# A change to a kernel

A Trainium2 kernel in raw Bass. Each change is traced through the code before it is run; then its result is given, and at the end why.

## The inputs

From the reference program:

~~~python
D_MODEL = 2048
BATCH = 1
SEQ = 256
DEPTH = 2
CHUNK = 64
N_MIXERS = 2
Q_BLOCK = 128
MLA_HEADS = 16
QK_NOPE = 128
QK_ROPE = 64
V_HEAD = 128
Q_LORA = 512
KV_LORA = 512
ROPE_THETA = 10000.0
MLA_QK = QK_NOPE + QK_ROPE
MLA_WIDTH = MLA_HEADS * V_HEAD
MLA_IN = Q_LORA + KV_LORA + QK_ROPE + MLA_WIDTH
ML_HEADS = 8
ML_QK = 128
ML_V = 256
ML_QK_WIDTH = ML_HEADS * ML_QK
ML_WIDTH = ML_HEADS * ML_V
CONV_W = 4
ML_IN = 2 * ML_QK_WIDTH + 2 * ML_WIDTH + 2 * ML_HEADS + ML_WIDTH
ALPHA = (2 * DEPTH) ** 0.25
BETA = (8 * DEPTH) ** -0.25
EPS = 1e-6
DEPTH_2 = 1
HEAD_DIM = 64
N_MIXERS_2 = 4
GROUP_WIDTH = D_MODEL // N_MIXERS_2
N_HEADS = GROUP_WIDTH // HEAD_DIM
NSA_KV_HEADS = 2
NSA_GQA = N_HEADS // NSA_KV_HEADS
CMP_LEN = 32
CMP_STRIDE = 16
SLC_LEN = 64
SLC_TOP = 16
WINDOW = 512
FORCE_BONUS = 1.0e3
N_BUCKETS = 32
MAX_DISTANCE = 1024
CONV_W_2 = 3
CHUNK_2 = 128
D_FF = -(-8 * D_MODEL // (3 * 256)) * 256
NEG_INF = -1.0e30
A_Q_COLS = N_HEADS * HEAD_DIM
def setup_inputs(seed=0):
    out = dict(first_inputs(seed))
    for name, value in second_inputs(seed + 1).items():
        if name != "x":
            out[name + "_2"] = value
    return out
def setup_inputs(seed=0):
    import zlib
    import numpy as np
    out = dict(_drawn_inputs(seed))
    spreads = {}
    factors = {'mla_q_norm': 8.0,
     'mla_kv_norm': 8.0,
     'ml_conv_b': 8.0,
     'ml_head_norm': 8.0,
     'q_gain_2': 4.564,
     'k_gain_2': 6.325}
    for name, (base, spread) in spreads.items():
        noise = np.random.default_rng([zlib.crc32(name.encode()), seed]).standard_normal(out[name].shape)
        drawn = base * np.exp(spread * noise) if base else spread * noise
        out[name] = __import__('jax').numpy.asarray(drawn.astype(out[name].dtype))
    for name, factor in factors.items():
        out[name] = (out[name] * factor).astype(out[name].dtype)
    return out
~~~

## The kernel

This version passes the check below. Parts that the changes do not touch are left out, as marked.

~~~python
import itertools
from contextlib import ExitStack
import numpy as np
import concourse.bass as bass
from concourse import mybir
F32 = mybir.dt.float32
I32 = mybir.dt.int32
FR = mybir.dt.float32r
BF = mybir.dt.bfloat16
ALU = mybir.AluOpType
ACT = mybir.ActivationFunctionType
AX = mybir.AxisListType.X
T = 256
DM = 2048
NEG = -1.0e30
EPS = 1e-6
# ... lines 17 to 34 left out
def weight_tiles():
    tiles = []
    def t_blocks(src, blocks, rows, ko=0, row0=0):
        for b, k in tile_order(len(blocks), rows // 128, ko if isinstance(ko, tuple) else (ko,)):
            tiles.append((src, row0 + k * 128, blocks[b], "w"))
    def r(a, n):
        return list(range(a, a + n))
    t_blocks("mla_w_in", [r(128 * b, 128) for b in range(8)] + [r(1024, 64) * 2], DM, 7)
    t_blocks("mla_w_in", [r(1088 + 128 * b, 128) for b in range(16)], DM)
    for g in range(4):
        t_blocks("mla_w_qb", [[192 * (4 * g + i) + 128 + 32 * half + j for i in range(4) for j in range(32)]
                              for half in range(2)], 512)
        t_blocks("mla_w_qb", [r(192 * (4 * g + i), 128) for i in range(4)], 512)
        t_blocks("mla_w_kvb", [r(256 * (4 * g + i), 128) for i in range(4)], 512)
        t_blocks("mla_w_kvb", [[256 * (4 * g + i) + 128 + j for i in range(4) for j in range(128)]], 512)
    t_blocks("mla_w_out", [r(128 * b, 128) for b in range(16)], DM, 3)
# ... lines 51 to 58 stand in the diff
             [r(kv + 128 * i, 128) for i in (0, 1, 2, 4)], DM, (AHEAD, 4))
    t_blocks("w_in_2", [r(kv + 128 * 3, 128) + r(kv + 128 * 5, 128) + r(1280, 24)], DM)
    b0 = 1304
    c0 = b0 + 1536
    d0 = c0 + 1024
# ... lines 64 to 77 left out
    for half, n_groups in enumerate(FFN_GROUPS):
# ... lines 79 to 112 left out
NP = _n
# ... lines 114 to 160 left out
class Stage:
    def __init__(self, name, n, nk, by, ko=0, width=0, kb=(3, 5, 6, 7), pair=True, half=True, ahead=0,
                 norm=None, held=False):
        self.name, self.n, self.nk, self.by, self.width, self.kb = name, n, nk, by, width, kb
        self.groups = ko if isinstance(ko, tuple) else (ko,)
        self.ko, self.ahead, self.norm = sum(self.groups), ahead, norm
        self.pair = pair and not width
        self.half = half and self.pair
        self.held = held or norm is not None
class Plan:
# ... lines 171 to 175 left out
        for i, (hf, _) in enumerate(self.places):
# ... lines 177 to 181 left out
        self.steps, self.now = {}, None
# ... lines 183 to 187 left out
        self.bank_of, self.out_count, self.half_count = {}, {}, {}
        self.outs = {"dve": 0, "act": 0}
        self.big, self.turn, self.taken = [0, 1, 2], 0, set()
        self.half_closed, self.loads_wait = {}, {}
    def section(self, name):
        self.now = self.steps.setdefault(name, [])
    def say(self, what, n=0):
        self.now.append((what, n))
# ... lines 196 to 215 left out
    def tile(self, stage, n, k, what="tile"):
        i = self.n_tile
        self.n_tile += 1
        hf = self.places[i][0]
        self.los(DEFER)
        if self.kinds[hf] == "w" and self.split_no[hf] not in self.lo_done:
            self.los(0)
        self.of_tile.append((stage, n, k))
        self.say(what, i)
        if self.last_tile[hf] == i:
            self.closes.add(i)
            if self.kinds[hf] == "w":
                self.pe_done.add(self.split_no[hf])
            else:
                self.half_empty(hf)
            self.next_his()
        return i
# ... lines 233 to 237 left out
    def out(self, st, n, half=0):
        self.say(st.name + " out", 2 * n + half if st.width else n)
        if st.half:
            self.half_count[st.name, n] = len(self.half_count) + 1
        by = st.by if isinstance(st.by, str) else st.by[n % 2]
        self.outs[by] += 1
        self.out_count[st.name, n, half] = (by, self.outs[by])
        self.taken.discard(self.bank_of[st.name, n, half])
    def proj(self, st, pre=None, by_k=False):
# ... lines 247 to 273 left out
    def proj_tm(self, st, every=4, out=True):
        for at, (n, k) in enumerate(tile_order(st.n, st.nk, st.groups)):
            if k == 0:
                for half in range(2):
                    self.bank_of[st.name, n, half] = self.next_bank()
            i = self.tile(st, n, k)
            if k == st.nk - 1:
                self.closes.add(i)
                if out:
                    for half in range(2):
                        self.out(st, n, half)
            if at % st.nk % every == every - 1 or at % st.nk == st.nk - 1:
                yield
    def pipe(self, n, stages, filler=None, pieces=0, at=(0,), order=None, shares=None):
        shares = shares or [1] * (n + len(stages) - 1)
        slots, k, done = sum(shares) * len(at), 0, 0
        for step in range(n + len(stages) - 1):
            for s in order or range(len(stages) - 1, -1, -1):
                if s in at:
                    k += shares[step]
                    go(filler, pieces * k // slots - done)
                    done = pieces * k // slots
                what, s = (s[1], s[0]) if isinstance(s, tuple) else (None, s)
                if 0 <= step - s < n:
                    if what:
                        self.say(what, step - s)
                    elif callable(stages[s]):
                        stages[s](step - s)
                    else:
                        self.say(stages[s], step - s)
# ... lines 304 to 311 left out
def go(gen, n=None):
    while gen is not None and (n is None or n > 0):
        if next(gen, "end") == "end":
            return
        n = None if n is None else n - 1
def then(*gens):
    for g in gens:
        yield from g
IN_PARTS = 4
X_PIECES = [(0, 1), (1, 1), (2, 2), (4, 4), (8, 4), (12, 4)]
STAGES = {}
for _s in [Stage("c", 9, 16, "dve", 7, 0, (0, 1, 2, 3, 4, 5, 6)), Stage("z", 16, 16, "dve"),
           *(Stage(f"qr{g}", 2, 4, "act", pair=False) for g in range(4)),
           *(Stage(f"qn{g}", 4, 4, "act", pair=False) for g in range(4)),
# ... lines 326 to 332 stand in the diff
           Stage("cv", 1, 16, "act", 0, 512), Stage("b", 12, 16, "dve"), Stage("wo2", 16, 16, "dve", KO, 0, (0, 1, 2, 3), half=False),
           Stage("ff0", 2 * FFN_GROUPS[0], 16, ("act", "dve"), 2, 512), Stage("dn0", 4, 4 * FFN_GROUPS[0], "dve", 0, 512),
           Stage("ff1", 2 * FFN_GROUPS[1], 16, ("act", "dve"), 0, 512), Stage("dn1", 4, 4 * FFN_GROUPS[1], "dve", 0, 512)]:
    STAGES[_s.name] = _s
def plan():
    p = Plan()
    say, st = p.say, STAGES
# ... lines 340 to 343 left out
    p.big = [7, 0, 1, 2]
# ... lines 345 to 358 left out
    p.big, p.turn = [0, 1, 2], 1
    p.section("z")
    zp = p.proj(st["z"])
# ... lines 362 to 403 left out
        for half in range(2):
# ... lines 405 to 434 left out
        last, steps = f"wo{layer}", {1: ["ln table"], 4: ["ln sums"], 5: ["ln stats"], 6: ["ln root"]}
        for at in range(29):
# ... lines 437 to 450 left out
    p.big = [3, 6, 7]
    go(wo)
    p.section("conv")
    p.big, p.turn = [0, 1, 2, 4, 5, 3, 6, 7], 0
# ... lines 455 to 463 left out
    p.big = [5]
    say("conv taps", 8)
    go(p.proj(st["gates"]))
    p.big, p.turn = [0, 1, 2, 4], 0
# ... lines 468 to 472 left out
    go(vp, 1)
    say("gate exp")
    go(vp, 1)
    say("gate sums")
    go(vp, 2)
# ... lines 478 to 501 stand in the diff
    norm(1, p1)
    go(p1)
    p.big, p.turn = [0, 1, 2, 4], 0
    vs = p.proj_tm(st["vsw"], out=False)
    p.out(st["p1"], 2)
# ... lines 507 to 531 left out
    steps = {0: [("p1 out", 6)], 1: [("rs add", 3)], 2: [("p1 out", 7)], 3: ["rs sum"], 4: ["rs"],
             5: ["rs turn", ("vsw out", 0)], 6: ["band out", ("vsw out", 1)], 8: ["band in", ("p1 scale", 1)],
             10: [("p1 scale", 0)], 13: [("cmp in", 0)], 14: [("qk squares", 0)], 15: [("cmp in", 1)],
             17: [("cmp in", 2)], 18: [("qk rstd", 0)], 19: [("cmp in", 3)], 21: [("qk scaled", 0), ("qk squares", 1)],
             23: [("qk rstd", 1)], 25: [("qk scaled", 1), ("qk squares", 2)], 27: [("zeros", 2), ("qk rstd", 2)],
             29: [("qk scaled", 2)]}
    for at in range(31):
# ... lines 539 to 548 left out
    dv = p.proj_tm(st["dv"], 2)
# ... lines 550 to 562 left out
    p.big = [0, 1, 2]
# ... lines 564 to 570 left out
        steps = {2: "cz scores", 4: "cz exp", 6: "cz weights", 8: "cz turn"}
        for at, _ in enumerate(gating()):
# ... lines 573 to 584 left out
    def scale(upto):
# ... lines 586 to 589 left out
    def fill():
# ... lines 591 to 610 left out
        for what in ("gn square", "gn fold", None, None, "gn total"):
# ... lines 612 to 636 left out
    for _ in range(10):
# ... lines 638 to 641 left out
    p.big, p.turn = [last_b, 5, 7, 4, 3, 6, 5, 7, last_b, *(b for b in (0, 1, 2) if b != last_b), 4], 0
# ... lines 643 to 645 left out
    p.big, p.turn = [b for b in range(8) if b not in late and b != 4] + [b for b in late if b != 4], 0
# ... lines 647 to 655 left out
    for half, n_groups in enumerate(FFN_GROUPS):
# ... lines 657 to 673 left out
        dn, per = p.proj_tm(st[f"dn{half}"], 2, out=False), 2 * n_groups
# ... lines 675 to 687 left out
        self.eng, self.sem, self.n = eng, sem, 0
# ... lines 689 to 692 left out
def build(nc, dr, out):
    with ExitStack() as ctx:
        def sem(name):
            return ctx.enter_context(nc.semaphore(name))
        pe, dv, ac, sp = nc.tensor, nc.vector, nc.scalar, nc.sync
        pl = plan()
        top = [-(-nc.sbuf_base // LINE) * LINE]
        def sb(name, cols, dt=F32, at=None):
            if at is None:
                at = top[0]
                top[0] += -(-4 * cols // LINE) * LINE
            return nc.alloc_sbuf_tensor_at(name, [128, cols], dt, offset=at)
        pv = sb("pv", NP)
        cst = sb("cst", NC_)
        small = sb("small", 64)
        mu_acc = sb("mu_acc", 2 * T)
        mu, acc = mu_acc[:, 0:T], mu_acc[:, T:2 * T]
# ... lines 710 to 715 left out
        a0_ = top[0]
        assert (nc.sbuf_usable_end - a0_) // 4 >= 21504
        AR = sb("AR", 21504, at=a0_)
        QKN = sb("QKN", 8192, at=xp0)
        posi = sb("posi", T, I32, at=a0_ + 4 * 19456)
        def ar(o, n):
            return AR[:, o:o + n]
        def ar_r(name, o, n):
            return sb(name, n, FR, at=a0_ + 4 * o)
        bank = [ctx.enter_context(nc.psum_tensor(f"bank{i}", [128, 512], F32)) for i in range(8)]
        def blk(t, i, n=1):
            return t[:, i * T:(i + n) * T]
        def hi_of(t, k):
            return blk(t, 2 * k)
        def lo_of(t, k):
            return blk(t, 2 * k + 1)
# ... lines 732 to 737 left out
        def pcol(name, i, rows=slice(0, 128), n=1):
            o = PCOL[name][0] + i
            return pv[rows, o:o + n]
# ... lines 741 to 748 left out
        ones, ident = C("ones"), C("ident")
# ... lines 750 to 766 left out
        sc = float(192 ** -0.5)
        LN_D = [ar(0, 4096), ar(8192, 4096)]
# ... lines 769 to 772 left out
                    "mrs": SQ[:, 768:1024], "A": SQ[:, 1024:2048], "B": SQ[:, 2048:3072], "S": SQ[:, 3072:3584],
                    "Q": SQ[:, 3584:4096]}
        UP = [ar_r("UP", 8192, 32 * UW), XP]
        def ahead_of(layer, k, low):
            return UP[layer][:, (2 * k + low) * UW:(2 * k + low + 1) * UW]
# ... lines 778 to 801 stand in the diff
        WK = 14848
        U_, CV, sgw, sgb = ar(WK + 3872, 1024), ar(WK + 4896, 1024), ar(10752, 1024), mu_acc
        kcn, GX, GA, sqk, ge, rsP, rsT = (ar(WK + 6080, 16), ar(WK + 6224, 48), ar(WK + 6272, 48),
                                          ar(WK + 6320, 16), ar(WK + 6336, 32), ar(WK + 6368, 256), ar(WK + 6624, 2))
# ... lines 806 to 828 left out
        nm = [small[:, 8 * i:8 * i + 4] for i in range(4)]
# ... lines 830 to 848 left out
        def by_token(n, half):
            return XT[:, half * DM + 512 * n:half * DM + 512 * (n + 1)]
# ... lines 851 to 853 left out
        s_out = {"dve": sem("s_out_dve"), "act": sem("s_out_act")}
# ... lines 855 to 858 left out
        s_cst, s_rv, s_bt, s_e8, s_hot, s_sgu, s_fin = (
            sem(n) for n in ("s_cst", "s_rv", "s_bt", "s_e8", "s_hot", "s_sgu", "s_fin"))
        s_xh, s_xl, s_ang, s_trig = sem("s_xh"), sem("s_xl"), sem("s_ang"), sem("s_trig")
        s_csq, s_ctot, s_crs = sem("s_csq"), sem("s_ctot"), sem("s_crs")
        s_nsc, s_nhi, s_nlo = sem("s_nsc"), sem("s_nhi"), sem("s_nlo")
        s_krr, s_kr12, s_krm, s_zraw, s_rope = sem("s_krr"), sem("s_kr12"), sem("s_krm"), sem("s_zraw"), sem("s_rope")
        s_msc, s_mmx, s_mex, s_mnm, s_mtr, s_mcp, s_mpv, s_mgt, s_mhi, s_mlo = (
            sem("s_mla_" + n) for n in ("sc", "mx", "ex", "nm", "tr", "cp", "pv", "gt", "hi", "lo"))
        s_lacc, s_ltot, s_lmu, s_lsh, s_lsq, s_lq, s_lsum, s_lvar, s_lrs = (
            sem("s_ln_" + n) for n in ("acc", "tot", "mu", "sh", "sq", "q", "sum", "var", "rs"))
        s_lsc, s_lxh, s_lxl, s_xsq, s_xsum = (
# ... lines 870 to 879 stand in the diff
            sem("s_" + n) for n in ("qsq", "qtot", "qrs", "qsc", "zb", "ge", "kcp"))
        s_g1, s_g1a, s_g2, s_g3, s_g4, s_g5z, s_g5e, s_g6, s_g7, s_g8 = (
            sem("s_st_" + n) for n in ("sc", "cp", "ln", "log", "tail", "z", "exp", "a", "pv", "out"))
        s_cz = sem("s_cz")
        s_sgel, s_sgst, s_sgrs, s_sgn, s_sgm, s_sgo = (sem("s_sg_" + n) for n in ("gel", "st", "rs", "nm", "mm", "out"))
        s_n1, s_n2s, s_n2, s_n3, s_n4, s_n5, s_n7a, s_n7, s_n6, s_n8, s_n9 = (
            sem("s_at_" + n) for n in ("sc", "bias", "mx", "exp", "nm", "tr", "cpa", "cp", "pv", "out", "sq"))
        s_bz, s_gsq, s_gred, s_gtot, s_grs = (sem("s_" + n) for n in ("bz", "gsq", "gred", "gtot", "grs"))
        s_xqs, s_fh, s_fl, s_ftot, s_rsF = (sem("s_" + n) for n in
                                                     ("xqs", "fh", "fl", "ftot", "rsF"))
        s_ftr, s_ahi, s_alo = (sem("s_" + n) for n in ("ftr", "ahi", "alo"))
        s_dnf = sem("s_dnf")
        s_tap, s_conv, s_zsl, s_raws, s_us = (sem("s_" + n) for n in ("tap", "conv", "zsl", "raws", "us"))
        def outed(name, n, half=0):
            by, count = pl.out_count[name, n, half]
            return s_out[by], count
        def halved(name, n):
            return s_half, pl.half_count[name, n]
        def done(name, n):
            return s_proj, pl.close_count[block_end[name, n]]
# ... lines 900 to 902 left out
        for i, (st, n, k) in enumerate(pl.of_tile):
# ... lines 904 to 928 left out
        def pe_program():
            free = {}
            def take(b):
                if b in free:
                    pe.wait_ge(*free[b])
            def mm(o, lhsT, rhs, start, stop):
                return pe.matmul(o, lhsT, rhs, start=start, stop=stop)
# ... lines 936 to 1040 left out
            for what, n in pl.steps["mla"]:
# ... lines 1042 to 1044 left out
                elif what == "scores":
                    S = bank[3 + h % 2]
# ... lines 1047 to 1083 left out
            def ln_sums(layer):
                W = ln_parts(layer)
# ... lines 1086 to 1096 left out
            for section in ("conv", "gates"):
                for what, n in pl.steps[section]:
                    if what == "tile":
                        tile(n)
                    elif what == "ln sums":
                        ln_sums(0)
                    elif what == "gate turn":
# ... lines 1104 to 1155 stand in the diff
                    tile(n)
                elif what == "ln sums":
                    ln_sums(1)
                elif what == "rs":
                    take(7)
# ... lines 1161 to 1201 left out
            for what, h in pl.steps["stick"]:
                if what == "tile":
                    tile(h)
                elif what == "d0":
                    S = bank[3 + h % 2]
# ... lines 1207 to 1246 left out
            for what, h in pl.steps["nsa"] + pl.steps["wo2"]:
# ... lines 1248 to 1286 left out
                elif what == "a4":
# ... lines 1288 to 1291 left out
                    for s in range(2):
                        B = bank[5 + s]
# ... lines 1294 to 1320 left out
        def act_program():
            chain = Chain(ac, s_achain)
            def hi(s):
                hf = pl.half_of[s]
                if s < IN_PARTS:
                    for part in (Q1, Q2):
                        if s == 0 and part == Q1:
                            ac.wait_ge(s_raw0a, 16)
                        else:
                            ac.wait_ge(*landed(hf))
                        ac.activation(w_slot(WH, s)[:, part], raw_half(hf)[:, part], ACT.Copy).then_inc(s_hi, 1)
                    return
                ac.wait_ge(*landed(hf))
                if s >= NW:
                    ac.wait_ge(s_proj, pl.half_closed[pl.half_of[s - NW]])
                ac.activation(w_slot(WH, s), raw_half(hf), ACT.Copy).then_inc(s_hi, 1)
            def second_half(name, n, dst, rows=128):
                ac.wait_ge(*done(name, n))
                ac.activation(dst, bank[pl.bank_of[name, n, 0]][0:rows, T:2 * T], ACT.Copy).then_inc(s_half, 1)
            def rstd(dst, src, n, eps):
                chain(ac.activation(dst, src, ACT.Ln, scale=1.0 / n, bias=ccol("eps", eps, dst.shape[0])))
                return ac.activation(dst, dst, ACT.Exp, scale=-0.5)
# ... lines 1343 to 1394 left out
            for what, n in pl.steps["mla"]:
# ... lines 1396 to 1417 left out
                elif what == "exp":
# ... lines 1419 to 1425 left out
                    ac.activation(p[:, 128:384], S[:, 128:384], ACT.Exp, scale=sc, bias=m[:, 1:2],
                                  accum_out=s[:, 1:2]).then_inc(s_mex, 1)
# ... lines 1428 to 1435 left out
            def ln_ahead(layer, n):
# ... lines 1437 to 1450 left out
                for k in {5: (0, 1), 6: (2, 3), 8: (4, 5), 9: (6, 7), 11: (8, 9), 12: (10, 11), 13: (12, 13),
                          14: (14,), 15: (15,)}.get(n, ()):
                    ac.activation(ahead_of(layer, k, 0)[:, 0:T], blk(LN_D[layer], k), ACT.Copy,
                                  scale=w[:, k:k + 1]).then_inc(s_uh, 1)
            def ln_root(layer):
                W = ln_parts(layer)
                ac.wait_ge(s_lvar, layer + 1)
                rstd(W["rs"], W["dd"], 1, 0).then_inc(s_lrs, 1)
            def ln_chunk(layer, g):
                if not 0 <= g < 8:
                    return
                D = LN_D[layer]
# ... lines 1463 to 1465 left out
                for k in (2 * g, 2 * g + 1):
                    w, b = (pcol("ln_w", k), pcol("ln_b", k)) if layer == 0 else (wn[:, k:k + 1], bn[:, k:k + 1])
                    ac.activation(hi_of(XP, k), blk(D, k), ACT.Identity, scale=w, bias=b)
                    ins = ac.activation(blk(X, k), blk(D, k), ACT.Identity, scale=pcol("ln_w", 16 * layer + k),
                                        bias=pcol("ln_b", 16 * layer + k))
                ins.then_inc(s_lxh, 1)
            def offset_part(name, n, dst):
# ... lines 1473 to 1476 left out
                ac.activation(dst, ln_parts(layer)["mrs"], ACT.Identity, scale=ww[n][:, 0:1],
                              bias=ww[n][:, 1:2]).then_inc(s_half, 1)
# ... lines 1479 to 1486 left out
            def conv_taps(n):
                if n >= 2:
                    conv_silu(n - 2)
                if n < 16:
                    ac.wait_ge(*outed("conv", n))
                    ac.activation(blk(QK, n), cs[n], ACT.Identity, scale=pcol("conv_w", 48 + n),
                                  bias=pcol("conv_b", n)).then_inc(s_tap, 1)
# ... lines 1494 to 1508 left out
            for what, n in pl.steps["gates"]:
# ... lines 1510 to 1516 left out
                elif what == "gate table":
                    exp_table()
                    ac.wait_ge(s_e8, 16)
                    ac.activation(E3[0:72, :], E8, ACT.Copy).then_inc(s_e3, 1)
                elif what == "gate exp":
                    ac.wait_ge(s_gates, 1)
                    chain(ac.activation(e1, ab, ACT.Exp))
                    ac.activation(e1, e1, ACT.Ln, bias=ones[0:8, 0:1]).then_inc(s_gates, 1)
# ... lines 1525 to 1596 stand in the diff
                if what == "hi":
                    hi(n)
                elif what == "p1 out":
                    (offset_part if n < AHEAD else second_half)("p1", n, blk(RAW, n))
                elif what == "wo1 squares":
# ... lines 1602 to 1658 left out
            for what, n in pl.steps["stick"]:
# ... lines 1660 to 1666 left out
                elif what == "cv out":
# ... lines 1668 to 1670 left out
                    ac.activation(CV[:, n * 512:(n + 1) * 512], bank[pl.bank_of["cv", 0, n]][:, :], ACT.Copy,
                                  scale=rsT[:, n:n + 1]).then_inc(s_out["act"], 1)
# ... lines 1673 to 1789 left out
        def dve_program():
            chain = Chain(dv, s_vchain)
            tt, ts, stt = dv.tensor_tensor, dv.tensor_scalar, dv.scalar_tensor_tensor
            def lo(s):
                if s < IN_PARTS:
                    for part, n in ((Q1, 1), (Q2, 2)):
                        dv.wait_ge(s_hi, 2 * s + n)
                        tt(w_slot(WL, s)[:, part], raw_half(s)[:, part], w_slot(WH, s)[:, part].bitcast(F32),
                           ALU.subtract).then_inc(s_lo, 1)
                    return
                dv.wait_ge(s_hi, parts_split(s))
                tt(w_slot(WL, s), raw_half(pl.half_of[s]), w_slot(WH, s).bitcast(F32), ALU.subtract).then_inc(s_lo, 1)
# ... lines 1802 to 1809 left out
            def whole(name, n, dst, rows=128):
                dv.wait_ge(*halved(name, n))
                tt(dst, psum(name, n)[0:rows, :], dst, ALU.add).then_inc(s_out["dve"], 1)
# ... lines 1813 to 1958 left out
            def ln_fold(layer):
                W, i6 = ln_parts(layer), 6 * layer
                D, B, S, Q = W["D"], W["B"], W["S"], W["Q"]
# ... lines 1962 to 1971 left out
            def res_out(layer, n):
                name, W, i6 = f"wo{layer}", ln_parts(layer), 6 * layer
                D, A, B, S, Q = W["D"], W["A"], W["B"], W["S"], W["Q"]
# ... lines 1975 to 2033 left out
            def ln_stats(layer):
                W = ln_parts(layer)
# ... lines 2036 to 2049 left out
            def ln_chunk(layer, g):
                W = ln_parts(layer)
# ... lines 2052 to 2062 left out
            def whole_ahead(name, n, dst):
                rs = ln_parts(("conv", "p1").index(name))["rs"]
# ... lines 2065 to 2102 left out
            for what, n in pl.steps["gates"]:
# ... lines 2104 to 2107 left out
                elif what == "gates out":
                    dv.wait_ge(*done("gates", 0))
                    ps = psum("gates", 0)
                    chain(ts(ip, ps[0:8, :], pcol("ib", 0, slice(0, 8)), None, ALU.add))
                    ts(fp, ps[32:40, :], pcol("fb", 0, slice(0, 8)), None, ALU.add).then_inc(s_out["dve"], 1)
# ... lines 2113 to 2118 stand in the diff
                    dv.wait_ge(s_gates, 2)
                    dv.memset(one8, 1.0)
                    chain(tt(lf, lf, e1, ALU.subtract))
# ... lines 2122 to 2141 stand in the diff
                elif what == "m1":
                    D = Dt[h % 2]
                    dv.wait_ge(s_m0, h + 1)
                    if h >= 2:
                        dv.wait_ge(s_m3, h - 1)
                    tt(D[:, 0:256], bank[3][:, 0:256], mC, ALU.add)
                    tt(D[:, 256:384], bank[3][:, 128:256], mC[:, 0:128], ALU.add).then_inc(s_m2, 1)
                elif what == "m3":
                    dv.wait_ge(s_m1, h + 1)
# ... lines 2151 to 2205 stand in the diff
                        tt(bn, pcol("ln_b", 16, slice(0, 128), 16), P("norm_mix"), ALU.mult).then_inc(s_wn, 1)
                        dv.wait_ge(s_wn, 2)
                    res_out(1, n)
                elif what == "ln fold":
                    ln_fold(1)
# ... lines 2211 to 2653 left out
~~~

## The check

Each version is built for the chip and then run in the instruction-level simulator with its race detector on. The run must end, and the outputs must be finite and agree with the reference within bounds. A version can fail by a data race, a semaphore race, a deadlock, NaN or inf, wrong values, a read of memory that it has not written, or a refusal by the build. The simulator fills memory that was never written with NaN and refuses most reads of bytes that still belong to an earlier tile.

## Change 1, to the kernel above

~~~diff
--- before.py
+++ after.py
@@ -51,8 +51,8 @@
     t_blocks("ml_w_in", [r(128 * b, 128) for b in range(16)], DM, (AHEAD, 4))
     t_blocks("ml_w_in", [r(6144, 8) * 4 + r(6152, 8)], DM)
     t_blocks("ml_w_in", [r(2048 + 512 * n, 512) for n in range(4)], DM)
-    t_blocks("ml_w_in", [r(4096 + 128 * b, 128) for b in range(16)], DM)
-    t_blocks("ml_w_in", [r(6160 + 128 * b, 128) for b in range(16)], DM)
+    t_blocks("ml_w_in", [r(4096 + 512 * n, 512) for n in range(4)], DM)
+    t_blocks("ml_w_in", [r(6160 + 512 * n, 512) for n in range(4)], DM)
     t_blocks("ml_w_out", [r(128 * b, 128) for b in range(16)], DM, KO)
     kv = 512
     t_blocks("w_in_2", [r(64 * i, 64) + r(64 * (4 + i), 64) for i in range(4)] +
@@ -326,7 +326,7 @@
            *(Stage(f"kn{g}", 4, 4, "dve", pair=False) for g in range(4)), *(Stage(f"v{g}", 1, 4, "act", 0, 512) for g in range(4)),
            Stage("wo0", 16, 16, "dve", 3, 0, (0, 1, 2), half=False, norm=0), Stage("conv", 16, 16, "dve", (AHEAD, 4), 0, (0, 1, 2, 4, 3, 5, 6, 7), ahead=AHEAD),
            Stage("gates", 1, 16, "dve", pair=False),
-           Stage("vm", 4, 16, "act", 0, 512), Stage("o", 16, 16, "dve"), Stage("mz", 16, 16, "dve"),
+           Stage("vm", 4, 16, "act", 0, 512), Stage("o", 4, 16, "dve", 0, 512), Stage("mz", 4, 16, "act", 0, 512),
            Stage("wo1", 16, 16, "dve", KO, half=False, norm=1), Stage("p1", 8, 16, "dve", (AHEAD, 4), 0, (0, 1, 2, 4, 3, 5, 6, 7), ahead=AHEAD, held=True),
            Stage("vsw", 1, 16, "dve", 0, 280),
            Stage("d", 8, 16, "dve"), Stage("dv", 1, 16, "dve", 0, 512), Stage("u", 4, 16, "dve"),
@@ -478,24 +478,38 @@
     say("gate turn")
     go(vp)
     p.section("mlstm")
-    p.big = [0, 1]
-    op, zp = p.proj(st["o"]), p.proj(st["mz"])
-    fill = then(op, itertools.islice(zp, 4))
-    p.pipe(8, [None, "m1", "m3", "m4", "m5", "m6", "m7"], fill, 68, (1, 3, 4, 5),
-           (4, (1, "m0"), 3, 2, (5, "m5 sum"), 6, 1, (4, "m5 squares"), 5),
-           [3] * 11 + [4] * 3)
+    p.big, p.turn = [0, 1, 2, 4], 0
+    def by_token(name, before):
+        for y, _ in enumerate(p.proj_tm(st[name], 1, out=False)):
+            b, at = divmod(y, 16)
+            for what in (before if b == 0 else mz_after(b - 1) if name == "mz" else o_after(b - 1)).get(at, ()):
+                if what[0] in ("o", "mz"):
+                    p.out(st[what[0]], what[1], what[2])
+                else:
+                    say(*what)
+            yield
+    def o_after(b):
+        return {1: [("o", b, 0)], 4: [("o", b, 1)]}
+    def mz_after(b):
+        return {0: [("mz cell", 2 * b)], 1: [("mz cell", 2 * b + 1)], 2: [("mz", b, 0)], 5: [("mz", b, 1)],
+                8: [("mz turn", 2 * b)], 9: [("mz low", 2 * b)], 11: [("mz turn", 2 * b + 1)],
+                12: [("mz low", 2 * b + 1)]}
+    fill = then(by_token("o", {}), by_token("mz", {**o_after(3), 13: [("cell sums", 0)], 15: [("o end", 0)]}))
+    p.pipe(8, [None, "m1", "m3", "m4", "m5"], fill, 76, (1, 3, 4), (4, 2, (1, "m0"), 1, 3))
+    p.section("mz")
     go(fill)
-    p.big = [0, 1, 2]
-    p.section("mz")
-    go(zp, 1)
-    say("o end")
-    go(zp)
     p.section("wo1")
     p.big, p.turn = [0, 1, 2, 3, 5, 6, 7], 0
     wo = p.proj(st["wo1"])
-    for n in (16, 17):
+    steps = {0: [("mz cell", 6), ("mz", 3, 0)], 1: [("mz cell", 7), ("mz", 3, 1)], 4: [("mz turn", 6)], 5: [("mz low", 6)],
+             6: [("mz turn", 7)], 7: [("mz low", 7)]}
+    for at in range(8):
+        for what in steps.get(at, ()):
+            if what[0] == "mz":
+                p.out(st["mz"], what[1], what[2])
+            else:
+                say(*what)
         go(wo, 1)
-        say("mz end", n)
     go(wo)
     p.section("p1")
     p1 = p.proj(st["p1"])
@@ -778,24 +792,29 @@
         def ahead_col(layer, c, low):
             return UP[layer][:, :].rearrange("p (k c) -> p k c", k=16)[:, :, low * UW + T + c:low * UW + T + c + 1]
         ww, ut = [small[:, 48 + 2 * i:50 + 2 * i] for i in range(AHEAD)], ar(17152, 256)
-        QK, Vm, O, HN = ar(0, 4096), ar(4096, 4096), ar(8192, 4096), ar(12288, 4096)
-        E8, E3 = AR[0:72, 16384:17408], sb("E3", 1024, BF, at=a0_ + 4 * 15360)
-        GR, G3 = AR[0:8, 14848:15360], sb("G3", 512, BF, at=a0_ + 4 * 20992)
+        QK, Vm, O, HN = ar(0, 4096), ar(4096, 4112), ar(8208, 4096), ar(12304, 4112)
+        E8, E3 = AR[0:72, 16384:17408], sb("E3", 1024, BF, at=a0_ + 4 * 20512)
+        GR, GM, G3 = AR[0:8, 14848:15104], AR[0:8, 15104:15360], sb("G3", 256, BF, at=a0_ + 4 * 21024)
         ip, fp, ab, e1, lf, Fc, ai, Mx, one8 = (AR[0:8, 12544 + i * T:12544 + (i + 1) * T] for i in range(9))
-        aT = small[:, 0:16]
+        aT, den, ssq, rsh = (small[:, 16 * i:16 * i + 16] for i in range(4))
         dk = float(128 ** -0.5)
-        Dt = [ar(16384 + 384 * i, 384) for i in range(2)]
-        At = [ar(17152 + 384 * i, 384) for i in range(2)]
-        cap = [ar(17920 + 256 * i, 256) for i in range(4)]
-        den = [ar(18944 + 256 * i, 256) for i in range(2)]
-        sqh = [ar(19456 + 512 * i, 512) for i in range(2)]
-        rsh = [ar(20480 + 256 * i, 256) for i in range(2)]
-        eo = [mu, acc]
-        cell_bank = [2] * 6 + [4, 3]
+        Dt = [ar(16416 + 384 * i, 384) for i in range(2)]
+        At = [ar(17184 + 384 * i, 384) for i in range(2)]
+        sqh = [ar(17952 + 256 * i, 256) for i in range(2)]
+        eo = [ar(18464 + 512 * i, 512) for i in range(2)]
+        ez = [ar(19488 + 512 * i, 512) for i in range(3)]
+        VW = T + 1
         HP = ar_r("HP", 0, 8192)
-        cs = [blk(O, i) for i in range(16)]
-        ez = [ar(16384 + 256 * i, 256) for i in range(3)]
-        hz = [ar(17152 + 256 * i, 256) for i in range(3)]
+        cs = [ar(8192 + 256 * i, 256) for i in range(16)]
+        def by_head(t, half, h):
+            o = VW * (8 * half + h)
+            return t[:, o:o + VW]
+        def o_of(half, n):
+            return O[:, 2048 * half + 512 * n:2048 * half + 512 * (n + 1)]
+        def o_head(half, h):
+            return O[:, 2048 * half + 256 * h:2048 * half + 256 * (h + 1)]
+        mz3 = [pl.bank_of["mz", 3, half] for half in range(2)]
+        TURN_BANK = [3, 5] * 3 + [b for b in (0, 1, 2, 4) if b not in mz3]
         MIX = ar(0, 4096)
         QZ, RAW, BT, VSW, DVt, DQ, DK, dsum = (ar(4096, 1024), ar(6144, 2048), ar(8192, 2048), ar(10240, 512),
                                                ar(10752, 1024), ar(11776, 2048), ar(13824, 1024), ar(0, 1024))
@@ -870,10 +889,10 @@
             sem("s_ln_" + n) for n in ("sc", "xh", "xl", "xsq", "xsum"))
         s_uh, s_ul, s_wn = sem("s_uh"), sem("s_ul"), sem("s_wn")
         s_e3, s_qk, s_gates = sem("s_e3"), sem("s_qk"), sem("s_gates")
-        s_m0, s_m1, s_m2, s_m4, s_m3, s_m5, s_m6, s_mnum, s_m7c, s_m7, s_m8, s_m9, s_m10 = (
-            sem("s_ml_" + n) for n in ("spread", "sc", "dec", "exp", "wt", "pv", "den", "num", "sq", "add", "sum", "rs",
-                                       "nm"))
-        s_oln, s_olg, s_oex, s_zh, s_zhi, s_zlo = (sem("s_" + n) for n in ("oln", "olg", "oex", "zh", "zhi", "zlo"))
+        s_m0, s_m1, s_m2, s_m4, s_m3, s_m5, s_mnum, s_msq, s_mcap, s_mden, s_mrs = (
+            sem("s_ml_" + n) for n in ("spread", "sc", "dec", "exp", "wt", "pv", "num", "sq", "cap", "den", "rs"))
+        s_oln, s_oex, s_oh, s_zg, s_ztr, s_zhi, s_zlo = (
+            sem("s_" + n) for n in ("oln", "oex", "oh", "zg", "ztr", "zhi", "zlo"))
         s_rsm, s_rsP, s_band, s_rvt, s_rtt, s_rsT, s_ga = (
             sem("s_" + n) for n in ("rsm", "rsP", "band", "rvt", "rtt", "rsT", "ga"))
         s_qsq, s_qtot, s_qrs, s_qsc, s_zb, s_ge, s_kcp = (
@@ -1104,52 +1123,49 @@
                         take(5)
                         pe.wait_ge(s_gates, 3)
                         pe.transpose(bank[5][:, 0:8], ai[:, 0:128], ident[0:8, 0:8])
-                        pe.transpose(bank[5][:, 8:16], ai[:, 128:256], ident[0:8, 0:8]).then_inc(s_gates, 1)
+                        pe.transpose(bank[5][:, 8:16], ai[:, 128:256], ident[0:8, 0:8])
+                        pe.transpose(bank[5][:, 16:24], GM[:, 0:128], ident[0:8, 0:8])
+                        pe.transpose(bank[5][:, 24:32], GM[:, 128:256], ident[0:8, 0:8]).then_inc(s_gates, 1)
                         free[5] = s_gates, 5
-            for what, h in pl.steps["mlstm"]:
+            for what, h in pl.steps["mlstm"] + pl.steps["mz"] + pl.steps["wo1"]:
                 if what == "tile":
                     tile(h)
                 elif what == "m0":
                     take(3)
                     if h == 0:
                         pe.wait_ge(s_e3, 1)
-                    mm(bank[3][:, 0:512], E3[0:72, 128 * h:128 * (h + 1)], G3[0:72, :], True, True).then_inc(s_m0, 1)
-                    free[3] = s_m4, h + 1
+                    mm(bank[3][:, 0:T], E3[0:72, 128 * h:128 * (h + 1)], G3[0:72, :], True, True).then_inc(s_m0, 1)
+                    free[3] = s_m2, h + 1
                 elif what == "m1":
-                    take(4)
+                    take(7)
                     if h == 0:
                         pe.wait_ge(s_qk, 16)
                         pe.wait_ge(*outed("vm", 3, 1))
                     q, k = blk(QK, h), blk(QK, 8 + h)
-                    mm(bank[4][:, 0:256], k[:, 0:128], q, True, True)
-                    mm(bank[4][:, 256:384], k[:, 128:256], q[:, 128:256], True, True).then_inc(s_m1, 1)
-                    free[4] = s_m3, h + 1
+                    mm(bank[7][:, 0:256], k[:, 0:128], q, True, True)
+                    mm(bank[7][:, 256:384], k[:, 128:256], q[:, 128:256], True, True).then_inc(s_m1, 1)
+                    free[7] = s_m3, h + 1
                 elif what == "m4":
-                    N, a = bank[5 + h % 2], At[h % 2]
-                    take(5 + h % 2)
-                    take(7)
+                    a = At[h % 2]
+                    take(5)
+                    take(6)
                     pe.wait_ge(s_m3, h + 1)
+                    v = [by_head(Vm, half, h) for half in range(2)]
+                    mm(bank[5][:, 0:VW], a[:, 0:128], v[0], True, True)
+                    mm(bank[6][:, 0:VW], a[:, 128:256], v[0], True, False)
+                    mm(bank[6][:, 0:VW], a[:, 256:384], v[1], False, True).then_inc(s_m5, 1)
+                    free[5] = free[6] = s_mnum, h + 1
+                elif what == "mz turn":
+                    b = TURN_BANK[h]
+                    take(b)
+                    pe.wait_ge(s_zg, 2 * (h // 2) + 2)
                     for c in range(2):
-                        vo = h * 256 + c * 128
-                        mm(N[:, c * T:(c + 1) * T], Vm[:, vo:vo + 128], a[:, 0:256], True, False)
-                        mm(N[:, c * T + 128:(c + 1) * T], Vm[:, 2048 + vo:2048 + vo + 128], a[:, 256:384], False, True)
-                    mm(bank[7][:, 0:T], ones, a[:, 0:256], True, False)
-                    mm(bank[7][:, 128:T], ones, a[:, 256:384], False, True).then_inc(s_m5, 1)
-                    free[5 + h % 2] = s_m7c, h + 1
-                    free[7] = s_m6, h + 1
-                elif what == "m6":
-                    b = cell_bank[h]
-                    take(b)
-                    pe.wait_ge(s_m7, h + 1)
-                    mm(bank[b][:, 0:T], ones, sqh[h % 2][:, 0:T], True, True).then_inc(s_m8, 1)
-                    free[b] = s_m9, h + 1
-            for what, n in pl.steps["mz"]:
-                if what == "tile":
-                    tile(n)
-            for what, n in pl.steps["wo1"]:
-                if what == "tile":
-                    tile(n)
-                elif what == "wo1 out" and n == 5:
+                        for half in range(2):
+                            ins = pe.transpose(bank[b][:, c * T + 128 * half:c * T + 128 * half + 128],
+                                               o_head(half, h)[:, 128 * c:128 * c + 128], ident)
+                    ins.then_inc(s_ztr, 1)
+                    free[b] = s_zlo, 2 * h + 2
+                elif what == "wo1 out" and h == 5:
                     ln_first_sum(1)
             for what, n in pl.steps["p1"] + pl.steps["d"]:
                 if what == "tile":
@@ -1525,72 +1541,65 @@
                 elif what == "vm out":
                     b, half = n // 2, n % 2
                     ac.wait_ge(*done("vm", b))
-                    ac.activation(Vm[:, half * 2048 + b * 512:half * 2048 + (b + 1) * 512],
-                                  bank[pl.bank_of["vm", b, half]][:, :], ACT.Copy).then_inc(s_out["act"], 1)
-            def o_gate(n):
-                e = eo[n % 2]
-                ac.wait_ge(*outed("o", n))
-                if n >= 2:
-                    ac.wait_ge(s_olg, n - 1)
-                chain(ac.activation(e, blk(O, n), ACT.Abs))
-                chain(ac.activation(e, e, ACT.Exp, scale=-1.0))
-                ac.activation(e, e, ACT.Ln, bias=ones[:, 0:1]).then_inc(s_oln, 1)
-                if n in (7, 11):
-                    m = n - 7
-                    ac.wait_ge(s_olg, m + 4)
-                    ac.activation(blk(O, m, 4), blk(O, m, 4), ACT.Exp).then_inc(s_oex, 1)
-            for what, n in pl.steps["mlstm"]:
+                    o = VW * (8 * half + 2 * b)
+                    ac.activation(Vm[:, o:o + 2 * VW].rearrange("p (h v) -> p h v", h=2)[:, :, 0:T],
+                                  bank[pl.bank_of["vm", b, half]][:, :].rearrange("p (h v) -> p h v", h=2),
+                                  ACT.Copy).then_inc(s_out["act"], 1)
+            def o_exp(n):
+                b, half = divmod(n, 2)
+                ac.wait_ge(*outed("o", b, half))
+                ac.activation(o_of(half, b), o_of(half, b), ACT.Exp).then_inc(s_oex, 1)
+            for what, n in pl.steps["mlstm"] + pl.steps["mz"] + pl.steps["wo1"]:
                 h = n
                 if what == "hi":
                     hi(n)
                 elif what == "m1":
                     D = Dt[h % 2]
-                    ac.wait_ge(s_m2, h + 1)
                     if h == 0:
                         ac.wait_ge(s_gates, 5)
+                        ac.activation(den, den, ACT.Exp).then_inc(s_mcap, 1)
+                    ac.wait_ge(s_m2, h + 1)
                     ac.activation(D[:, 0:256], D[:, 0:256], ACT.Exp, bias=aT[:, h:h + 1])
-                    ac.activation(D[:, 256:384], D[:, 256:384], ACT.Exp, bias=aT[:, 8 + h:9 + h])
-                    if h >= 4:
-                        ac.wait_ge(s_m6, h - 3)
-                    ac.activation(cap[h % 4], bank[3][:, 256:512], ACT.Exp).then_inc(s_m4, 1)
-                elif what == "m5 squares":
+                    ac.activation(D[:, 256:384], D[:, 256:384], ACT.Exp, bias=aT[:, 8 + h:9 + h]).then_inc(s_m4, 1)
+                elif what == "m5":
                     ac.wait_ge(s_mnum, h + 1)
-                    if h >= 2:
-                        ac.wait_ge(s_m8, h - 1)
-                    ac.activation(sqh[h % 2], bank[5 + h % 2][:, :], ACT.Square)
-                    ac.activation(den[h % 2], den[h % 2], ACT.Square, scale=(2 * EPS) ** 0.5).then_inc(s_m7c, 1)
-                elif what == "m7":
-                    ac.wait_ge(s_m8, h + 1)
-                    if h >= 2:
-                        ac.wait_ge(s_m10, h - 1)
-                    rstd(rsh[h % 2], bank[cell_bank[h]][:, 0:T], 256, 4).then_inc(s_m9, 1)
+                    for half in range(2):
+                        if h:
+                            ac.wait_ge(s_msq, 2 * h - 1 + half)
+                        ac.activation(sqh[half], by_head(HN, half, h)[:, 0:T], ACT.Square,
+                                      accum_out=ssq[:, 8 * half + h:8 * half + h + 1]).then_inc(s_msq, 1)
                 elif what == "o out":
-                    second_half("o", n, blk(O, n))
-                    if n:
-                        o_gate(n - 1)
-            for what, n in pl.steps["mz"] + pl.steps["wo1"]:
-                if what == "hi":
-                    hi(n)
+                    b, half = divmod(n, 2)
+                    e = eo[n % 2]
+                    ac.wait_ge(*done("o", b))
+                    if n >= 2:
+                        ac.wait_ge(*outed("o", b - 1, half))
+                    chain(ac.activation(e, bank[pl.bank_of["o", b, half]][:, :], ACT.Abs))
+                    chain(ac.activation(e, e, ACT.Exp, scale=-1.0))
+                    ac.activation(e, e, ACT.Ln, bias=ones[:, 0:1]).then_inc(s_oln, 1)
+                    if n >= 1:
+                        o_exp(n - 1)
+                elif what == "cell sums":
+                    ac.wait_ge(s_mden, 1)
+                    ac.activation(den, den, ACT.Square, scale=(256 * EPS) ** 0.5).then_inc(s_mden, 1)
+                    ac.wait_ge(s_mden, 3)
+                    rstd(rsh, ssq, 256, 4).then_inc(s_mrs, 1)
                 elif what == "o end":
-                    o_gate(15)
-                    for m in (8, 12):
-                        ac.wait_ge(s_olg, m + 4)
-                        ac.activation(blk(O, m, 4), blk(O, m, 4), ACT.Exp).then_inc(s_oex, 1)
+                    o_exp(7)
                     ac.preload_act_table(ACT.Silu)
-                elif what in ("mz out", "mz end"):
-                    if n == 0:
-                        ac.wait_ge(s_m10, 8)
-                    if n < 16:
-                        if n >= 3:
-                            ac.wait_ge(s_zh, n - 2)
-                        second_half("mz", n, ez[n % 3])
-                    if 0 <= n - 2:
-                        ac.wait_ge(s_zh, n - 1)
-                        ac.activation(hi_of(HP, n - 2), hz[(n - 2) % 3], ACT.Copy).then_inc(s_zhi, 1)
-                    if 0 <= n - 1 < 16:
-                        e = ez[(n - 1) % 3]
-                        ac.wait_ge(*outed("mz", n - 1))
-                        ac.activation(e, e, ACT.Silu).then_inc(s_zsl, 1)
+                elif what == "mz out":
+                    b, half = divmod(n, 2)
+                    ac.wait_ge(*done("mz", b))
+                    if n >= 3:
+                        ac.wait_ge(s_zg, n - 2)
+                    ac.activation(ez[n % 3], bank[pl.bank_of["mz", b, half]][:, :], ACT.Silu).then_inc(s_out["act"], 1)
+                elif what == "mz turn":
+                    ac.wait_ge(s_ztr, h + 1)
+                    if h == 0:
+                        ac.wait_ge(s_m5, 8)
+                    for c in range(2):
+                        ac.activation(hi_of(HP, 2 * h + c), bank[TURN_BANK[h]][:, c * T:(c + 1) * T], ACT.Copy,
+                                      scale=pcol("head_norm", 2 * h + c)).then_inc(s_zhi, 1)
                 elif what == "wo1 squares":
                     ln_ahead(1, n)
             for what, n in pl.steps["p1"] + pl.steps["d"]:
@@ -2113,6 +2122,9 @@
                     dv.wait_ge(*outed("gates", 0))
                 elif what == "gate exp":
                     stt(ab, fp, -1.0, fp, ALU.mult, ALU.min).then_inc(s_gates, 1)
+                    for half in range(2):
+                        o = VW * 8 * half
+                        dv.memset(Vm[:, o:o + 8 * VW].rearrange("p (h v) -> p h v", h=8)[:, :, T:VW], 1.0)
                     chain(dv.memset(G3[0:72, :], 0.0))
                 elif what == "gate sums":
                     chain(ts(lf, fp, 0.0, None, ALU.min))
@@ -2122,20 +2134,16 @@
                     chain(dv.tensor_tensor_scan(Fc, one8, lf, 0.0, ALU.mult, ALU.add))
                     chain(tt(ai, ip, Fc, ALU.subtract))
                     chain(dv.tensor_tensor_scan(Mx, ai, ai, 0.0, ALU.max, ALU.max))
-                    chain(ts(GR[:, 0:T], Mx, -1.0, None, ALU.mult))
-                    chain(tt(GR[:, T:2 * T], GR[:, 0:T], Fc, ALU.subtract))
+                    chain(ts(GR, Mx, -1.0, None, ALU.mult))
+                    tt(GM, GR, Fc, ALU.subtract)
                     for o in (0, 32):
                         chain(dv.tensor_copy(G3[o:o + 8, :], GR))
                         chain(tt(GR, GR, G3[o:o + 8, :], ALU.subtract))
                     dv.tensor_copy(G3[64:72, :], GR).then_inc(s_gates, 1)
                 elif what == "gate turn":
                     dv.wait_ge(s_gates, 4)
-                    dv.tensor_copy(aT, bank[5][:, 0:16]).then_inc(s_gates, 1)
-            def o_log(n):
-                o = blk(O, n)
-                dv.wait_ge(s_oln, n + 1)
-                stt(o, o, 0.0, eo[n % 2], ALU.min, ALU.subtract).then_inc(s_olg, 1)
-            for what, n in pl.steps["mlstm"]:
+                    dv.tensor_copy(small[:, 0:32], bank[5][:, 0:32]).then_inc(s_gates, 1)
+            for what, n in pl.steps["mlstm"] + pl.steps["mz"] + pl.steps["wo1"]:
                 h = n
                 if what == "lo":
                     lo(n)
@@ -2151,55 +2159,45 @@
                     dv.wait_ge(s_m4, h + 1)
                     if h >= 2:
                         dv.wait_ge(s_m5, h - 1)
-                    stt(At[h % 2], bank[4][:, 0:384], dk, Dt[h % 2], ALU.mult, ALU.mult).then_inc(s_m3, 1)
+                    stt(At[h % 2], bank[7][:, 0:384], dk, Dt[h % 2], ALU.mult, ALU.mult).then_inc(s_m3, 1)
                 elif what == "m5":
-                    d = den[h % 2]
                     dv.wait_ge(s_m5, h + 1)
-                    if h >= 2:
-                        dv.wait_ge(s_m7, h - 1)
-                    chain(tt(d, bank[7][:, 0:T], cap[h % 4], ALU.max))
-                    stt(d, bank[7][:, 0:T], -1.0, d, ALU.mult, ALU.max).then_inc(s_m6, 1)
+                    for half in range(2):
+                        ins = dv.tensor_copy(by_head(HN, half, h), bank[5 + half][:, 0:VW])
+                    ins.then_inc(s_mnum, 1)
+                elif what == "o out":
+                    b, half = divmod(n, 2)
+                    dv.wait_ge(s_oln, n + 1)
+                    stt(o_of(half, b), bank[pl.bank_of["o", b, half]][:, :], 0.0, eo[n % 2], ALU.min,
+                        ALU.subtract).then_inc(s_out["dve"], 1)
+                elif what == "cell sums":
+                    dn = HN.rearrange("p (s v) -> p s v", v=VW)[:, :, T]
+                    dv.wait_ge(s_mcap, 1)
+                    dv.wait_ge(s_mnum, 8)
+                    chain(tt(den, dn, den, ALU.max))
+                    stt(den, dn, -1.0, den, ALU.mult, ALU.max).then_inc(s_mden, 1)
+                    dv.wait_ge(s_mden, 2)
+                    dv.wait_ge(s_msq, 16)
+                    stt(ssq, den, 1e30, ssq, ALU.min, ALU.add).then_inc(s_mden, 1)
+                elif what == "mz cell":
+                    if h == 0:
+                        dv.wait_ge(s_mrs, 1)
+                        dv.wait_ge(s_oex, 8)
+                    for half in range(2):
+                        ins = stt(o_head(half, h), by_head(HN, half, h)[:, 0:T], rsh[:, 8 * half + h:8 * half + h + 1],
+                                  o_head(half, h), ALU.mult, ALU.mult)
+                    ins.then_inc(s_oh, 1)
+                elif what == "mz out":
+                    b, half = divmod(n, 2)
+                    dv.wait_ge(s_oh, 2 * b + 2)
+                    dv.wait_ge(*outed("mz", b, half))
+                    tt(o_of(half, b), o_of(half, b), ez[n % 3], ALU.mult).then_inc(s_zg, 1)
+                elif what == "mz low":
+                    dv.wait_ge(s_zhi, 2 * h + 2)
                     for c in range(2):
-                        ins = ts(HN[:, 512 * h + c * T:512 * h + (c + 1) * T], bank[5 + h % 2][:, c * T:(c + 1) * T],
-                                 pcol("head_norm", 2 * h + c), None, ALU.mult)
-                    ins.then_inc(s_mnum, 1)
-                elif what == "m5 sum":
-                    s = sqh[h % 2]
-                    dv.wait_ge(s_m7c, h + 1)
-                    chain(tt(s[:, 0:T], s[:, 0:T], s[:, T:2 * T], ALU.add))
-                    stt(s[:, 0:T], den[h % 2], 1e30, s[:, 0:T], ALU.min, ALU.add).then_inc(s_m7, 1)
-                elif what == "m7":
-                    hv = HN[:, 512 * h:512 * (h + 1)].rearrange("p (c t) -> p c t", c=2)
-                    dv.wait_ge(s_m9, h + 1)
-                    tt(hv, hv, rsh[h % 2].rearrange("p (o t) -> p o t", o=1).broadcast_to([128, 2, T]),
-                       ALU.mult).then_inc(s_m10, 1)
-                elif what == "o out":
-                    whole("o", n, blk(O, n))
-                    if n:
-                        o_log(n - 1)
-            for what, n in pl.steps["mz"] + pl.steps["wo1"]:
-                if what == "lo":
-                    lo(n)
-                elif what == "o end":
-                    o_log(15)
-                elif what in ("mz out", "mz end"):
-                    if n < 16:
-                        whole("mz", n, ez[n % 3])
-                    if 0 <= n - 2:
-                        j = n - 2
-                        dv.wait_ge(s_zhi, j + 1)
-                        tt(lo_of(HP, j), hz[j % 3], hi_of(HP, j).bitcast(F32), ALU.subtract).then_inc(s_zlo, 1)
-                    if 0 <= n - 1 < 16:
-                        j = n - 1
-                        e = ez[j % 3]
-                        if j == 0:
-                            dv.wait_ge(s_oex, 4)
-                            dv.wait_ge(s_m10, 8)
-                        if j >= 3:
-                            dv.wait_ge(s_zlo, j - 2)
-                        dv.wait_ge(s_zsl, j + 1)
-                        chain(tt(e, e, blk(O, j), ALU.mult))
-                        tt(hz[j % 3], e, blk(HN, j), ALU.mult).then_inc(s_zh, 1)
+                        k = 2 * h + c
+                        stt(lo_of(HP, k), bank[TURN_BANK[h]][:, c * T:(c + 1) * T], pcol("head_norm", k),
+                            hi_of(HP, k).bitcast(F32), ALU.mult, ALU.subtract).then_inc(s_zlo, 1)
                 elif what == "wo1 out":
                     if n == 0:
                         tt(wn, pcol("ln_w", 16, slice(0, 128), 16), P("norm_mix"), ALU.mult).then_inc(s_wn, 1)
~~~

### Trace

1. Hunks, in the diff's order.
   - Weights: `o` and `mz` columns become 4 blocks of 512.
   - Stages: `o` (dve) and `mz` (act) become width 512, n = 4.
   - Plan: new `by_token`, `o_after`, `mz_after`; a five-stage pipe with 76 pieces; the last `mz` block is finished inside the `wo1` section.
   - Layout: Vm and HN get 257-word heads. O, E3, G3, Dt, At, sqh, eo, ez move. `small` is split into aT, den, ssq, rsh. TURN_BANK is new.
   - Semaphores: adds s_msq, s_mcap, s_mden, s_mrs, s_oh, s_zg, s_ztr.
   - PE: four gate transposes; m0 in bank 3, m1 in 7, m4 in 5 and 6; "mz turn".
   - ACT: strided vm out, o_exp, m5 squares, cell sums, Silu, turn copies.
   - DVE: ones memset, GM, m5 copies, o out, cell sums, mz cell, mz out, mz low.

2. Layout, in AR words. QK is 0..4096, Vm 4096..8208, O 8208..12304, HN 12304..16416, Dt 16416..17184, At 17184..17952, sqh 17952..18464, eo 18464..19488, ez 19488..21024, E3 20512..21024 (1024 bf16 = 512 words), G3 21024..21152. AR ends at 21504. Does ez[2], at 20512..21024, overwrite E3 too early? ez[2] is first written for mz n = 2, after `ac.wait_ge(*done("mz", b))` with b = 1. The pipe runs 76 yields, 64 of `o` and 12 of `mz` block 0, so block 1 closes on PE after m0 of h = 7. The Trainium skill states that matmuls start and complete in program order, so E3's last read is over. Closed.

3. E8 (16384..17408) under Dt: DVE m1 waits s_m0, PE's first m0 waits s_e3, and ACT raises s_e3 on the copy that reads E8. Closed. HP (0..8192) over QK and Vm: ACT's "mz turn" waits `s_m5, 8`, which follows every m1 and m4. Closed.

4. Gates. `tt(GM, GR, Fc, ALU.subtract)` is followed by copies and by the increment of s_gates to 3 on the same engine. VectorE's queue is strict FIFO by the Trainium skill, and PE waits 3 before it reads GM. The four transposes fill bank 5 columns 0..32, and `small[:, 0:32]` gives aT at 0..16 and den at 16..32, index 8*half + h. dn is column 256 of each 257-word slot, in the same index. The layouts agree.

5. Ones column: who writes it before m4? DVE's memset in "gate exp" covers column 256 of all 16 slots; vm out writes `[:, :, 0:T]` only. PE's m4 waits s_m3, raised later on DVE. Closed.

6. Pipe, head h. PE issues m0 and m1 at step h+1, and DVE m1 and ACT m1 fall in that step. DVE m3 is at h+2, PE m4 at h+3, and DVE and ACT m5 at h+4. For h = 0, s_m0 reaches 1, s_m2 1, s_m4 1, s_m3 1, s_m5 1, s_mnum 1. For h = 4, m4 takes banks 5 and 6 on `s_mnum, 4`, raised by m5(3) at the start of step 7, where m4(4) is last. For h = 7 the counts end at 8. No wait points forward here. sqh[half] waits s_msq 2h-1+half, exactly the count left by the previous head.

7. `o`: ACT out n raises s_oln to n+1, DVE waits n+1, and ACT runs o_exp(n-1) after DVE's out n-1. The reuse of eo[n%2] waits outed(b-1, half). The eighth s_oex comes from "o end". Cell sums: s_mden goes 1 (DVE), 2 (ACT), 3 (DVE), each with its wait in turn. Both close.

8. "mz cell" and "mz out" meet through s_oh. DVE raises it once per "mz cell": `ins.then_inc(s_oh, 1)` after the two halves, so cells 0..h leave h+1. DVE's "mz out" has `b, half = divmod(n, 2)` and `dv.wait_ge(s_oh, 2 * b + 2)`. Does every "mz out" come after cell 2b+1?
   - Blocks b = 0, 1, 2: `mz_after` puts cell 2b at yield 0, cell 2b+1 at yield 1, the outs at yields 2 and 5. For b = 0 the wait is 2 and s_oh is 2; for b = 2 the wait is 6 and s_oh is 6. Met.
   - Block b = 3 is not served by `mz_after`, since `by_token` calls it with b-1 and the last call is `mz_after(2)`. It is in the wo1 steps: `{0: [("mz cell", 6), ("mz", 3, 0)], 1: [("mz cell", 7), ("mz", 3, 1)], ...`. At 0 the plan says "mz cell" 6, then `p.out(st["mz"], 3, 0)`, which says "mz out" with 2*3+0 = 6. "mz cell" 7 is said only at 1.

9. DVE's stream for this, from `pl.steps["mlstm"] + pl.steps["mz"] + pl.steps["wo1"]` in list order: cell 6 leaves s_oh = 7; then "mz out" 6 waits for s_oh >= 8. The eighth increment belongs to cell 7, later in the same stream behind that wait. Could another engine raise s_oh? It is named only in the list of semaphores, in DVE's "mz cell" and in this wait; ACT's and PE's new branches never touch it. Could the plan reorder the two? `say` appends to `self.now`, and `out` calls `say` at once. Nothing printed moves entries. DVE therefore stops for ever at 7 of 8.

10. Consequences. s_zg stays at 6. PE's "mz turn" 6 waits `s_zg, 2 * (6 // 2) + 2` = 8 and stops too. No `wo1` output can complete, since k = 12..15 of HP are never written.

11. Remaining places. TURN_BANK: `o` and `mz` alternate over banks 0, 1, 2, 4 by pairs, so mz3 holds one pair and turns 6 and 7 the other; eight entries result if the rotation is the plain one (`next_bank` is left out). s_zhi and s_zlo rise once per k, 16 in all. The value path agrees: 256*EPS times den squared added to the sum of squares, then divided by 256. The lines of `proj` that fix how far `wo1` goes per yield are left out, but step 9 does not depend on them.

12. Weighing. The layout, the pipe and the gates close. The wait on s_oh for block 3 fails on every schedule, because the wait and its last increment are on one in-order engine, the wait first. No earlier fault was found. The forecast is a hang at DVE's "mz out" 6 in the `wo1` section.

Verdict before the run: it deadlocks (chance of passing: 3 in 100).

### Result

The version deadlocked.

~~~text
DeadlockException: Deadlock detected!
simulate(): machine quiescent with 38 timeline(s) still parked — deadlock:
  core 0 I-12675: parked on SemWait { wait: SyncWait { sync_type: semaphore, id: 105, ant_name: Some("s_lo"), wait_mode: sem_ge_imm, wait_value: Some(245), wait_reg: None }, receive_overhead_ns: 29 }
  core 0 I-2525: p
~~~

## Trying a fix

Steps 8 and 9 found it: DVE's "mz out" 6 waits for s_oh 8 while "mz cell" 7 stands behind it. The message, cut at "I-2525: p", shows a wait for s_lo 245, likely PE's for a later weight split behind that stop. Cell 7 must precede the out.

~~~diff
--- before.py
+++ after.py
@@ -502,5 +502,5 @@
     p.big, p.turn = [0, 1, 2, 3, 5, 6, 7], 0
     wo = p.proj(st["wo1"])
-    steps = {0: [("mz cell", 6), ("mz", 3, 0)], 1: [("mz cell", 7), ("mz", 3, 1)], 4: [("mz turn", 6)], 5: [("mz low", 6)],
+    steps = {0: [("mz cell", 6), ("mz cell", 7), ("mz", 3, 0)], 1: [("mz", 3, 1)], 4: [("mz turn", 6)], 5: [("mz low", 6)],
              6: [("mz turn", 7)], 7: [("mz low", 7)]}
     for at in range(8):
~~~

Both cells now precede "mz out" 6, so s_oh is 8 at its wait, s_zg can reach 8 and turns 6 and 7 can run. Blocks 0 to 2 already have this order. The remaining risk is hidden behind the stop: if the left-out lines of proj put tiles with k = 12 or more before "mz turn" 6, PE hangs again, and LN_D[1] reuses the words of O. Neither looks likely. Chance of passing: 77 in 100.

The patched version passed the check.

The run confirms that with both cells said first "mz out" 6 gets its count, and that turns 6 and 7 follow without a second hang in the simulator; on a chip the patched version was not run. The patch cures the fault. It gives up only one `wo1` yield between cells 6 and 7, and all of the change stays. "Likely PE's" and the forecast about `proj` rested on left-out lines.

## Why change 1 failed

A wait and the increment that it needs, both in one in-order stream, must stand increment first. The order here comes from the code, where `say` and `p.out` append in turn; the Trainium skill calls VectorE's queue strict FIFO. A chip would hang too; not run.

Before the change, DVE's first product in "mz out" waited for `s_m10, 8`, and all eight increments came from "m7" in the mlstm section, earlier in DVE's own stream.

The trace in hindsight. The forecast was right, and steps 8 and 9 decided it.

Step 6 is false in "exactly the count left by the previous head": head h-1 leaves s_msq at 2h, while half 0 waits for 2h-1 (for h = 1, 1 against 2), the count after that buffer's own last use; no hazard follows.

Step 10 says "mz turn" 6 "stops too"; the printed part of the message shows only an s_lo wait, so whether PE got that far is open.

Step 11 rested on the left-out `next_bank`; the patched version keeps TURN_BANK and passed, so that doubt closes in the simulator.

To carry over. When a stage's last block is finished by a separate hand-written schedule, take each wait whose increments come from the waiting in-order engine itself, and count it against the increments already said there, not against the total that the schedule eventually makes.
